# GpSimd port-hold adds before the indirect row gathers and the row scatter-adds of the expert phase

A Trainium2 kernel in raw Bass, reviewed for correctness before it was run.

## The reference

~~~python
import math
import jax, jax.numpy as jnp
from jax import lax
import numpy as np
D_MODEL = 1024
BATCH = 1
SEQ = 2048
DEPTH = 1
MIX_WIDTH = D_MODEL
ATTN_WIDTH = MIX_WIDTH // 2
SSM_WIDTH = MIX_WIDTH - ATTN_WIDTH
N_ATTN_HEADS = 4
ATTN_HEAD_DIM = ATTN_WIDTH // (2 * N_ATTN_HEADS)
ATTN_VALUE_DIM = 2 * ATTN_HEAD_DIM
Q_BLOCK = 128
SSM_GROUP = 16
N_SSM_GROUPS = SSM_WIDTH // SSM_GROUP
SSM_STATE = 64
DT_MIN = 1e-3
DT_MAX = 1e-1
N_EXPERT_GROUPS = 4
EXPERTS_PER_GROUP = 8
N_EXPERTS = N_EXPERT_GROUPS * EXPERTS_PER_GROUP
TOP_K_INNER = 2
EXPERT_FF = 512
MOE_BLOCK = 128
IN_COLS = 3 * ATTN_WIDTH + SSM_WIDTH
RMS_EPS = 1e-6
kernel_name = "hymba_diffattn_s5_hiermoe_block"
def rmsnorm(x, gain):
    xf = x.astype(jnp.float32)
    y = xf * lax.rsqrt(jnp.mean(xf * xf, axis=-1, keepdims=True) + RMS_EPS) * gain.astype(jnp.float32)
    return y.astype(x.dtype)
def lambda_init_fn(layer_idx):
    return 0.8 - 0.6 * math.exp(-0.3 * layer_idx)
def alibi_slopes(n_heads):
    return jnp.asarray(2.0 ** (-8.0 * np.arange(1, n_heads + 1) / n_heads), dtype=jnp.float32)
def diff_attention(q, k, v, lam, subln_gain, lambda_init):
    b_, s_ = q.shape[:2]
    n_qblocks = s_ // Q_BLOCK
    scale = ATTN_HEAD_DIM ** -0.5
    qb = (q * scale).reshape(b_, n_qblocks, Q_BLOCK, N_ATTN_HEADS, 2, ATTN_HEAD_DIM)
    qb = qb.transpose(1, 0, 3, 4, 2, 5)
    kt = k.transpose(0, 2, 3, 1, 4)
    vt = v.transpose(0, 2, 1, 3)
    slopes = alibi_slopes(N_ATTN_HEADS)
    kpos = jnp.arange(s_)
    def block(args):
        q_blk, i = args
        qpos = i * Q_BLOCK + jnp.arange(Q_BLOCK)
        dist = (qpos[:, None] - kpos[None, :]).astype(jnp.float32)
        bias = jnp.where(dist >= 0, -slopes[:, None, None] * dist, -jnp.inf)
        scores = jnp.einsum('bhmqd,bhmkd->bhmqk', q_blk, kt).astype(jnp.float32)
        scores = scores + bias[None, :, None]
        p = jax.nn.softmax(scores, axis=-1)
        a = p[:, :, 0] - lam * p[:, :, 1]
        return jnp.einsum('bhqk,bhkv->bhqv', a.astype(vt.dtype), vt)
    o = lax.map(block, (qb, jnp.arange(n_qblocks)))
    o = o.transpose(1, 0, 3, 2, 4).reshape(b_, s_, N_ATTN_HEADS, ATTN_VALUE_DIM)
    o = rmsnorm(o, subln_gain) * (1.0 - lambda_init)
    return o.reshape(b_, s_, ATTN_WIDTH)
def s5_branch(u, lam_re, lam_im, log_dt, b_re, b_im, c_re, c_im, d_skip, w_glu, b_glu, ssm_gain):
    b_, s_ = u.shape[:2]
    f32 = jnp.float32
    uf = u.astype(f32).reshape(b_, s_, N_SSM_GROUPS, SSM_GROUP)
    lam = lax.complex(lam_re.astype(f32), lam_im.astype(f32))
    dt = jnp.exp(log_dt.astype(f32))[:, None]
    lam_bar = jnp.exp(lam * dt)
    b_c = lax.complex(b_re.astype(f32), b_im.astype(f32))
    b_bar = ((lam_bar - 1.0) / lam)[..., None] * b_c
    bu = jnp.einsum('gnc,bsgc->bsgn', b_bar, uf.astype(jnp.complex64))
    a = jnp.broadcast_to(lam_bar, bu.shape)
    def combine(left, right):
        a_l, b_l = left
        a_r, b_r = right
        return a_r * a_l, a_r * b_l + b_r
    _, states = lax.associative_scan(combine, (a, bu), axis=1)
    c_c = lax.complex(c_re.astype(f32), c_im.astype(f32))
    y = jnp.einsum('gcn,bsgn->bsgc', c_c, states).real + d_skip.astype(f32) * uf
    y = jax.nn.gelu(y.reshape(b_, s_, SSM_WIDTH))
    y = y * jax.nn.sigmoid(y @ w_glu.astype(f32) + b_glu.astype(f32))
    return rmsnorm(y, ssm_gain).astype(u.dtype)
def hier_moe(h, w_router_group, b_router_group, w_router_expert, b_router_expert, w_gate, w_up, w_down):
    n_tok = h.shape[0]
    hf = h.astype(jnp.float32)
    g_logits = hf @ w_router_group.astype(jnp.float32) + b_router_group.astype(jnp.float32)
    g_prob = jax.nn.softmax(g_logits, axis=-1)
    g_sel = jnp.argmax(g_logits, axis=-1)
    p_group = jnp.take_along_axis(g_prob, g_sel[:, None], axis=1)
    e_logits = (hf @ w_router_expert.astype(jnp.float32) + b_router_expert.astype(jnp.float32))
    e_logits = e_logits.reshape(n_tok, N_EXPERT_GROUPS, EXPERTS_PER_GROUP)
    e_in = jnp.take_along_axis(e_logits, g_sel[:, None, None], axis=1)[:, 0]
    e_prob = jax.nn.softmax(e_in, axis=-1)
    top_p, top_i = lax.top_k(e_prob, TOP_K_INNER)
    gates = p_group * top_p
    expert_id = g_sel[:, None] * EXPERTS_PER_GROUP + top_i
    n_assign = n_tok * TOP_K_INNER
    flat_e = expert_id.reshape(-1)
    flat_tok = jnp.repeat(jnp.arange(n_tok), TOP_K_INNER)
    flat_g = gates.reshape(-1)
    order = jnp.argsort(flat_e)
    se, stok, sg = flat_e[order], flat_tok[order], flat_g[order]
    counts = jnp.bincount(flat_e, length=N_EXPERTS)
    start = jnp.cumsum(counts) - counts
    padded = ((counts + MOE_BLOCK - 1) // MOE_BLOCK) * MOE_BLOCK
    pend = jnp.cumsum(padded)
    pstart = pend - padded
    dest = pstart[se] + (jnp.arange(n_assign) - start[se])
    n_rows = ((n_assign + N_EXPERTS * (MOE_BLOCK - 1) + MOE_BLOCK - 1) // MOE_BLOCK) * MOE_BLOCK
    n_blocks = n_rows // MOE_BLOCK
    rows = jnp.zeros((n_rows, h.shape[1]), h.dtype).at[dest].set(h[stok])
    block_e = jnp.minimum(jnp.searchsorted(pend, jnp.arange(n_blocks) * MOE_BLOCK, side='right'), N_EXPERTS - 1)
    def expert_block(args):
        xb, e = args
        hid = jax.nn.silu(xb @ w_gate[e]) * (xb @ w_up[e])
        return hid @ w_down[e]
    out = lax.map(expert_block, (rows.reshape(n_blocks, MOE_BLOCK, -1), block_e)).reshape(n_rows, -1)
    return jax.ops.segment_sum(out[dest] * sg[:, None].astype(out.dtype), stok, num_segments=n_tok)
def setup_inputs(seed: int = 0) -> dict:
    key = jax.random.key(seed)
    ks = jax.random.split(key, 32)
    f32 = jnp.float32
    L, D = DEPTH, D_MODEL
    nrm = lambda k, shape, s: jax.random.normal(k, shape, f32) * s
    n_idx = jnp.arange(SSM_STATE, dtype=f32)
    return {
        "x": jax.random.normal(ks[0], (BATCH, SEQ, D), f32),
        "norm_attn": 1.0 + nrm(ks[1], (L, D), 0.02),
        "w_in": nrm(ks[2], (L, D, IN_COLS), D ** -0.5),
        "lambda_q1": nrm(ks[3], (L, ATTN_HEAD_DIM), 0.1),
        "lambda_k1": nrm(ks[4], (L, ATTN_HEAD_DIM), 0.1),
        "lambda_q2": nrm(ks[5], (L, ATTN_HEAD_DIM), 0.1),
        "lambda_k2": nrm(ks[6], (L, ATTN_HEAD_DIM), 0.1),
        "attn_subln": 1.0 + nrm(ks[7], (L, ATTN_VALUE_DIM), 0.02),
        "ssm_lam_re": -0.5 + nrm(ks[8], (L, N_SSM_GROUPS, SSM_STATE), 0.01),
        "ssm_lam_im": math.pi * n_idx + nrm(ks[9], (L, N_SSM_GROUPS, SSM_STATE), 0.01),
        "ssm_log_dt": jax.random.uniform(ks[10], (L, N_SSM_GROUPS), f32, math.log(DT_MIN), math.log(DT_MAX)),
        "ssm_b_re": nrm(ks[11], (L, N_SSM_GROUPS, SSM_STATE, SSM_GROUP), (2 * SSM_GROUP) ** -0.5),
        "ssm_b_im": nrm(ks[12], (L, N_SSM_GROUPS, SSM_STATE, SSM_GROUP), (2 * SSM_GROUP) ** -0.5),
        "ssm_c_re": nrm(ks[13], (L, N_SSM_GROUPS, SSM_GROUP, SSM_STATE), (2 * SSM_STATE) ** -0.5),
        "ssm_c_im": nrm(ks[14], (L, N_SSM_GROUPS, SSM_GROUP, SSM_STATE), (2 * SSM_STATE) ** -0.5),
        "ssm_d": nrm(ks[15], (L, N_SSM_GROUPS, SSM_GROUP), 1.0),
        "w_glu": nrm(ks[16], (L, SSM_WIDTH, SSM_WIDTH), SSM_WIDTH ** -0.5),
        "b_glu": nrm(ks[17], (L, SSM_WIDTH), 0.01),
        "ssm_norm": 1.0 + nrm(ks[18], (L, SSM_WIDTH), 0.02),
        "w_out": nrm(ks[19], (L, MIX_WIDTH, D), MIX_WIDTH ** -0.5),
        "norm_moe": 1.0 + nrm(ks[20], (L, D), 0.02),
        "w_router_group": nrm(ks[21], (L, D, N_EXPERT_GROUPS), D ** -0.5),
        "b_router_group": nrm(ks[22], (L, N_EXPERT_GROUPS), 0.01),
        "w_router_expert": nrm(ks[23], (L, D, N_EXPERTS), D ** -0.5),
        "b_router_expert": nrm(ks[24], (L, N_EXPERTS), 0.01),
        "w_gate": nrm(ks[25], (L, N_EXPERTS, D, EXPERT_FF), D ** -0.5),
        "w_up": nrm(ks[26], (L, N_EXPERTS, D, EXPERT_FF), D ** -0.5),
        "w_down": nrm(ks[27], (L, N_EXPERTS, EXPERT_FF, D), EXPERT_FF ** -0.5),
        "norm_final": 1.0 + nrm(ks[28], (D,), 0.02),
    }
def reference(x, norm_attn, w_in, lambda_q1, lambda_k1, lambda_q2, lambda_k2, attn_subln,
              ssm_lam_re, ssm_lam_im, ssm_log_dt, ssm_b_re, ssm_b_im, ssm_c_re, ssm_c_im, ssm_d,
              w_glu, b_glu, ssm_norm, w_out, norm_moe, w_router_group, b_router_group,
              w_router_expert, b_router_expert, w_gate, w_up, w_down, norm_final):
    b_, s_, d_ = x.shape
    for l in range(DEPTH):
        h = rmsnorm(x, norm_attn[l])
        proj = h @ w_in[l]
        q = proj[..., :ATTN_WIDTH].reshape(b_, s_, N_ATTN_HEADS, 2, ATTN_HEAD_DIM)
        k = proj[..., ATTN_WIDTH:2 * ATTN_WIDTH].reshape(b_, s_, N_ATTN_HEADS, 2, ATTN_HEAD_DIM)
        v = proj[..., 2 * ATTN_WIDTH:3 * ATTN_WIDTH].reshape(b_, s_, N_ATTN_HEADS, ATTN_VALUE_DIM)
        u = proj[..., 3 * ATTN_WIDTH:]
        lam_init = lambda_init_fn(l)
        lam = (jnp.exp(jnp.sum(lambda_q1[l].astype(jnp.float32) * lambda_k1[l].astype(jnp.float32)))
               - jnp.exp(jnp.sum(lambda_q2[l].astype(jnp.float32) * lambda_k2[l].astype(jnp.float32)))
               + lam_init)
        attn_out = diff_attention(q, k, v, lam, attn_subln[l], lam_init)
        ssm_out = s5_branch(u, ssm_lam_re[l], ssm_lam_im[l], ssm_log_dt[l], ssm_b_re[l], ssm_b_im[l],
                            ssm_c_re[l], ssm_c_im[l], ssm_d[l], w_glu[l], b_glu[l], ssm_norm[l])
        x = x + jnp.concatenate([attn_out, ssm_out], axis=-1) @ w_out[l]
        h = rmsnorm(x, norm_moe[l]).reshape(b_ * s_, d_)
        x = x + hier_moe(h, w_router_group[l], b_router_group[l], w_router_expert[l], b_router_expert[l],
                         w_gate[l], w_up[l], w_down[l]).reshape(b_, s_, d_)
    return rmsnorm(x, norm_final)
_drawn_inputs = setup_inputs
def setup_inputs(seed=0):
    import zlib
    import numpy as np
    out = dict(_drawn_inputs(seed))
    spreads = {}
    factors = {'lambda_q1': 3.684,
     'lambda_k1': 2.846,
     'lambda_q2': 8.0,
     'attn_subln': 4.919,
     'ssm_lam_re': 8.0,
     'b_glu': 8.0,
     'ssm_norm': 4.341,
     'norm_moe': 4.752,
     'b_router_group': 5.578,
     'b_router_expert': 8.0,
     'norm_final': 2.738}
    for name, (base, spread) in spreads.items():
        noise = np.random.default_rng([zlib.crc32(name.encode()), seed]).standard_normal(out[name].shape)
        drawn = base * np.exp(spread * noise) if base else spread * noise
        out[name] = __import__('jax').numpy.asarray(drawn.astype(out[name].dtype))
    for name, factor in factors.items():
        out[name] = (out[name] * factor).astype(out[name].dtype)
    return out
~~~

## The kernel before

This version passed the check below.

Parts that the change does not touch are left out, as marked.

~~~python
from contextlib import ExitStack, contextmanager
import math
import numpy as np
import concourse.bass as bass
import concourse.mybir as mybir
F32 = mybir.dt.float32
I32 = mybir.dt.int32
F32R = mybir.dt.float32r
ALU = mybir.AluOpType
ACT = mybir.ActivationFunctionType
AX = mybir.AxisListType
P = 128
SEQ = 2048
D = 1024
KT = D // P
NT = SEQ // P
HEADS = 4
HD = 64
VD = 128
SW = 512
NG = 32
GC = 16
NS = 64
CH = 8
NCH = SEQ // CH
GB = 8
NB = NG // GB
BANK = 512
EPS = 1e-6
SLOPES = [2.0 ** (-8.0 * (h + 1) / HEADS) for h in range(HEADS)]
LAM_INIT = 0.8 - 0.6 * math.exp(-0.3 * 0)
NE = 32
NEG = 4
EPG = 8
FF = 512
NBLK = 64
PARTS = 4
PART = D // PARTS
QUAD = P // PARTS
MIN_BLK = 2 * SEQ // P
BIG = 3.0e38
KSLOTS = 5
EARLY = 3
META_ID = NBLK
META_BLOCKS, META_EXPERTS, META_LATER = (NBLK + NE + 1 + n for n in range(3))
META = NBLK + NE + 4
@contextmanager
def phase_semaphores(nc):
    taken = []
    def sem(name):
        taken.append(nc.alloc_semaphore(name=name))
# ... lines 52 to 55 left out
class Placed:
    KIB = 1024
# ... lines 58 to 126 left out
def norm_project_prepare(nc, ident, r8, shared, a, d):
    V, UU, Q, K = 2, 3, 0, 1
    HB = 4
    NHB = NG // HB
    RING = 12
    P1 = 2 * NT
    UNITS = 64
# ... lines 134 to 136 left out
    with ExitStack() as ctx:
        U = shared.U
# ... lines 139 to 141 left out
        bank = [ctx.enter_context(nc.psum_tensor(f"a_bank{i}", [P, BANK], F32)) for i in range(8)]
# ... lines 143 to 161 left out
        TT = sb("table_tmp", [P, 2, HB, NCH // 2])
# ... lines 163 to 201 left out
        WITH_TILE = 2
# ... lines 203 to 206 left out
        with nc.Block() as block:
# ... lines 208 to 683 left out
            def _(pe):
# ... lines 685 to 702 left out
                def batch(b):
# ... lines 704 to 712 left out
                    for g in range(HB):
                        G = b * HB + g
# ... lines 715 to 776 left out
def s5_groups(nc, ident, r8, shared, a, d):
    NP = NG // 2
    with ExitStack() as ctx:
# ... lines 780 to 783 left out
        bank = [ctx.enter_context(nc.psum_tensor(f"b_bank{i}", [P, BANK], F32)) for i in range(8)]
# ... lines 785 to 798 left out
        with nc.Block() as block:
# ... lines 800 to 826 left out
            def _(dve):
                for p in range(NP):
# ... lines 829 to 845 left out
                    for e in range(2):
                        G = 2 * p + e
# ... lines 848 to 854 left out
            def _(act):
                def gelu(p):
                    act.wait_ge(y_done, p + 1)
                    for e in range(2):
                        G = 2 * p + e
# ... lines 860 to 884 left out
            def _(pe):
# ... lines 886 to 908 left out
                def outputs(p):
# ... lines 910 to 918 left out
                    for e in range(2):
                        G = 2 * p + e
# ... lines 921 to 936 left out
def s5_gate(nc, ident, ones, shared, srs, a, d):
    HALF = CH
    with ExitStack() as ctx:
# ... lines 940 to 943 left out
        bank = [ctx.enter_context(nc.psum_tensor(f"g_bank{i}", [P, BANK], F32)) for i in range(8)]
# ... lines 945 to 963 left out
        with nc.Block() as block:
# ... lines 965 to 1068 left out
            def _(pe):
# ... lines 1070 to 1078 left out
                def sums(t):
                    pe.wait_ge(added, 3 * (t + 1))
                    for i in range(4):
                        last = pe.matmul(bank[7][:, 4 * t + i:4 * t + i + 1], total[:, t % 2, i * P:(i + 1) * P], ones[:, 0:1],
                                         start=True, stop=True)
                    last.then_inc(sum_done, 1)
# ... lines 1085 to 1105 left out
def attention(nc, ident, ones, shared, oT, wo, a, d):
    UN = HEADS * NT
    SLOTS = 6
    FIRST_HELD, SECOND_HELD = 4, 2
    LATER = 3
    GRP = 4
# ... lines 1112 to 1116 left out
    NORM_AT = [(h + 1) * NT + LATER + 2 for h in range(HEADS - 1)]
    HEAD_T_AT = {n + 2 + t: (h, 2 * t) for h, n in enumerate(NORM_AT) for t in range(2)}
    with ExitStack() as ctx:
# ... lines 1120 to 1122 left out
        bank = [ctx.enter_context(nc.psum_tensor(f"c_bank{i}", [P, BANK], F32)) for i in range(8)]
# ... lines 1124 to 1126 left out
        S = at("scores", [P, FIRST_HELD, SEQ], 52), at("scores_second", [P, SECOND_HELD, SEQ], 52 + 8 * FIRST_HELD)
# ... lines 1128 to 1355 left out
def out_projection(nc, ident, ones, oT, wo_first, srs, logits, const, a, d):
    W = NEG + NE
    under = lambda name: nc.alloc_sbuf_tensor_at(name, [P, KT, BANK], F32R, offset=nc.sbuf_base - KT * BANK * 4)
    with ExitStack() as ctx:
        hTl = under("h2T_lo")
        sb = lambda name, shape, dt=F32: ctx.enter_context(nc.sbuf_tensor(name, shape, dt))
        sem = ctx.enter_context(phase_semaphores(nc))
        bank = [ctx.enter_context(nc.psum_tensor(f"d_bank{i}", [P, BANK], F32)) for i in range(8)]
# ... lines 1364 to 1390 left out
        GR = 4
# ... lines 1392 to 1395 left out
        with nc.Block() as block:
# ... lines 1397 to 1429 left out
            def _(pool):
                const.fill(pool, ones)
            @block.scalar
            def _(act):
# ... lines 1434 to 1610 left out
class RouteConstants:
    def __init__(self, nc, ctx, sem):
        sb = lambda name, shape, dt=F32: ctx.enter_context(nc.sbuf_tensor(name, shape, dt))
# ... lines 1614 to 1616 left out
        self.step = sem("constant_step")
    def fill(self, pool, ones):
        ints = self.count[:].bitcast(I32)
        pool.iota(ints[:, 0:NT], pattern=[[P, NT]], base=0, channel_multiplier=1).then_inc(self.step, 1)
# ... lines 1621 to 1631 left out
        pool.tensor_scalar(self.thr[:], self.count[:, 0:NT], float(P), None, ALU.mult).then_inc(self.step, 1)
        pool.affine_select(out=self.earlier[:], in_=ones[:], pattern=[[1, P]], compare_op=ALU.is_gt, fill=0.0,
                           base=0, channel_multiplier=-1).then_inc(self.step, 1)
        pool.wait_ge(self.step, 10)
def route(nc, ident, ones, logits, const, ids, gate_ids, meta, store, a, d):
    W = NEG + NE
    with ExitStack() as ctx:
        sb = lambda name, shape, dt=F32: ctx.enter_context(nc.sbuf_tensor(name, shape, dt))
        sem = ctx.enter_context(phase_semaphores(nc))
        bank = [ctx.enter_context(nc.psum_tensor(f"r_bank{i}", [P, BANK], F32)) for i in range(4)]
# ... lines 1642 to 1655 left out
        A = sb("assigned", [P, 2, NT, NEG, EPG])
        M = sb("assigned_any", [P, NT, NE], F32R)
# ... lines 1658 to 1668 left out
        primed, spare_st, gates_done, gates_st = (sem(n) for n in ("primed", "spare_rows_stored", "gates_done", "gates_stored"))
        raw, whi, wlo, halves = store.raw, store.hi, store.lo, store.halves
        w_in, hi_done, lo_done = store.w_in, store.hi_done, store.lo_done
        with nc.Block() as block:
            @block.sync
            def _(sp):
                for w in range(2):
                    for i in range(2):
                        sp.dma_start(raw[w][:, halves[i]], store.source(a, w, slice(0, 1), i)).then_inc(w_in[w][i], 16)
                sp.wait_ge(gates_done, 1)
                sp.dma_start(d["gates"][0:2 * SEQ].rearrange("(t p k) o -> p t (k o)", p=P, k=2), gates[:]).then_inc(gates_st, 16)
                sp.wait_ge(gates_st, 16)
            @block.gpsimd
            def _(pool):
                for i in range(2):
                    pool.dma_start(raw[2][:, halves[i]], store.source(a, 2, slice(0, 1), i)).then_inc(w_in[2][i], 16)
                pool.memset(store.out[:], 0.0).then_inc(primed, 1)
                pool.wait_ge(primed, 1)
                pool.dma_start(d["x1"][SEQ:SEQ + P], store.out[:]).then_inc(store.out_st, 16)
                pool.dma_start(d["h2"][SEQ:SEQ + P], store.out[:]).then_inc(spare_st, 16)
                pool.dma_start(d["gates"][2 * SEQ:].rearrange("(p k) o -> p (k o)", k=2), store.out[:, 0:2]).then_inc(spare_st, 16)
                pool.memset(store.spare[:, 0:1], 0.0).then_inc(store.hh_done, 1)
                pool.memset(store.spare[:, 1:2], 0.0).then_inc(store.hl_done, 1)
                pool.memset(store.spare[:, 2:3], 0.0).then_inc(store.d_used, 2)
                pool.wait_ge(store.out_st, 16)
                pool.wait_ge(spare_st, 32)
                pool.wait_ge(ids_ready, 1)
                store.gather(pool, ones, ids, d, 0)
            @block.scalar
            def _(act):
# ... lines 1699 to 1712 left out
            def _(pe):
                pe.wait_ge(any_ready, 1)
                m = M[:].rearrange("p t e -> p (t e)")
                pe.matmul(bank[1][:], ones[:].bitcast(F32R), m, start=True, stop=True).then_inc(total_done, 1)
                pe.matmul(bank[0][:], const.earlier[:], m, start=True, stop=False)
                for t in range(NT - 1):
                    last = pe.matmul(bank[0][:, (t + 1) * NE:NT * NE].rearrange("p (t e) -> p t e", e=NE), ones[:].bitcast(F32R),
                                     M[:, t:t + 1].to_broadcast([P, NT - 1 - t, NE]), start=False, stop=t == NT - 2)
                last.then_inc(pref_done, 1)
# ... lines 1722 to 1733 left out
            def _(dve):
                step = Step(dve, r_step)
                Lg, Le = logits[:, :, 0:NEG], logits[:, :, NEG:W]
                wide = lambda t, n: t.to_broadcast([P, NT, n])
                def first_max(val, n, mxt, idx, out, tmp):
                    step(dve.tensor_reduce(mxt[:], val, AX.X, ALU.max))
                    step(dve.tensor_tensor(tmp[:], val, wide(mxt[:], n), ALU.is_ge))
                    cnt = count[:, 0:n].rearrange("p (o n) -> p o n", o=1).to_broadcast([P, NT, n])
                    step(dve.scalar_tensor_tensor(tmp[:], tmp[:], -64.0, cnt, ALU.mult, ALU.add))
                    step(dve.tensor_reduce(idx[:], tmp[:], AX.X, ALU.min))
                    step(dve.tensor_tensor(out[:], tmp[:], wide(idx[:], n), ALU.is_equal))
                first_max(Lg, NEG, gmax, gidx, goh, g_eq)
                dve.tensor_tensor(gex[:], Lg, wide(gmax[:], NEG), ALU.subtract).then_inc(exp_in, 1)
                for g in range(NEG):
                    o = wide(goh[:, :, g:g + 1], EPG)
                    e = Le[:, :, g * EPG:(g + 1) * EPG]
                    if g == 0:
                        step(dve.tensor_tensor(ein[:], e, o, ALU.mult))
                    else:
                        step(dve.tensor_tensor(etmp[:], e, o, ALU.mult))
                        step(dve.tensor_tensor(ein[:], ein[:], etmp[:], ALU.add))
                first_max(ein[:], EPG, m1, i1, oh1, etmp)
                dve.tensor_tensor(eex[:], ein[:], wide(m1[:], EPG), ALU.subtract).then_inc(exp_in, 1)
                dve.wait_ge(exp_in, 2)
                step(dve.scalar_tensor_tensor(ein[:], oh1[:], -BIG, ein[:], ALU.mult, ALU.add))
                first_max(ein[:], EPG, m2, i2, oh2, etmp)
                dve.tensor_tensor(p2[:], m2[:], m1[:], ALU.subtract).then_inc(exp_in, 1)
                for k, oh in enumerate((oh1, oh2)):
                    g4 = goh[:].rearrange("p t (g o) -> p t g o", o=1).to_broadcast([P, NT, NEG, EPG])
                    e4 = oh[:].rearrange("p t (o e) -> p t o e", o=1).to_broadcast([P, NT, NEG, EPG])
                    step(dve.tensor_tensor(A[:, k], g4, e4, ALU.mult))
                Ak = [A[:, k].rearrange("p t g e -> p t (g e)") for k in range(2)]
                dve.tensor_tensor(M[:], Ak[0], Ak[1], ALU.add).then_inc(any_ready, 1)
                dve.wait_ge(exp_done, 3)
                step(dve.tensor_reduce(gsum[:], gex[:], AX.X, ALU.add))
                step(dve.tensor_reduce(esum[:], eex[:], AX.X, ALU.add))
                step(dve.tensor_tensor(gsum[:], gsum[:], esum[:], ALU.mult))
                step(dve.reciprocal(gates[:, :, 0], gsum[:, :, 0]))
                dve.tensor_tensor(gates[:, :, 1], gates[:, :, 0], p2[:, :, 0], ALU.mult).then_inc(gates_done, 1)
                dve.wait_ge(hi_done[0], 1)
                dve.tensor_tensor(wlo[0][:, halves[0]], raw[0][:, halves[0]], whi[0][:, halves[0]], ALU.subtract).then_inc(lo_done[0], 1)
                dve.wait_ge(total_done, 1)
                step(dve.tensor_reduce(total[:], bank[1][:].rearrange("p (t e) -> p e t", e=NE), AX.X, ALU.add))
                step(dve.tensor_tensor(big[:], total[:].rearrange("p (e o) -> p e o", o=1).to_broadcast([P, NE, NT]),
                                       thr[:].rearrange("p (o j) -> p o j", o=1).to_broadcast([P, NE, NT]), ALU.is_gt))
                step(dve.tensor_reduce(nblk[:], big[:], AX.X, ALU.add))
                step(dve.tensor_scalar(nblk[:, 0:1], nblk[:, 0:1], 1.0, None, ALU.max))
                step(dve.tensor_tensor_scan(pend[:], ones[:, 0:NE], nblk[:], 0.0, ALU.mult, ALU.add))
                step(dve.tensor_tensor(sbase[:], pend[:], nblk[:], ALU.subtract))
                step(dve.tensor_scalar(sbase[:], sbase[:], float(P), None, ALU.mult))
                dve.wait_ge(pref_done, 1)
                step(dve.tensor_tensor(rank[:], bank[0][:].rearrange("p (t e) -> p t e", e=NE), sbase[:].rearrange("p (o e) -> p o e", o=1).to_broadcast([P, NT, NE]), ALU.add))
                step(dve.tensor_scalar(filled[:], nblk[:], 0.0, None, ALU.is_gt))
                step(dve.tensor_tensor_scan(order[:], ones[:, 0:NE], filled[:], 0.0, ALU.mult, ALU.add))
                step(dve.tensor_scalar(below[:, 0], pend[:], tok[:, 0:1], None, ALU.is_le))
                step(dve.tensor_tensor(below[:, 0], below[:, 0], filled[:], ALU.mult))
                step(dve.tensor_scalar(below[:, 1], order[:], tok[:, 0:1], None, ALU.is_le))
                dve.tensor_reduce(per_row[:], below[:], AX.X, ALU.add).then_inc(facts_ready, 1)
                for k in range(2):
                    step(dve.tensor_tensor(at_rank[:], Ak[k], rank[:], ALU.mult))
                    step(dve.tensor_reduce(df[:], at_rank[:], AX.X, ALU.add))
                    step(dve.tensor_copy(dest[:, k], df[:, :, 0]))
                    step(dve.tensor_scalar(place_i[:, k, 0], dest[:, k], P - 1, None, ALU.bitwise_and))
                    step(dve.tensor_scalar(place_i[:, k, 1], dest[:, k], 7, None, ALU.logical_shift_right))
                    step(dve.tensor_copy(place[:, k], place_i[:, k]))
                    for h in range(2):
                        ts = slice(8 * h, 8 * h + 8)
                        along = lambda t, n: t.rearrange("p (t o) -> p t o", o=1).to_broadcast([P, 8, n])
                        every = lambda t, n: t.rearrange("p (o n) -> p o n", o=1).to_broadcast([P, 8, n])
                        step(dve.tensor_tensor(is_block[:], every(count[:, 0:NBLK], NBLK), along(place[:, k, 1, ts], NBLK), ALU.is_equal))
                        dve.tensor_tensor(at_row[:, k, ts], every(count[:], P), along(place[:, k, 0, ts], P), ALU.is_equal).then_inc(slots_ready, 1)
                        dve.tensor_tensor(at_block[:, k, ts], is_block[:], along(pair[:, k, ts], NBLK), ALU.mult).then_inc(slots_ready, 1)
                        dve.wait_ge(slots_ready, 4 * k + 2 * h + 2)
                dve.wait_ge(facts_psum, 1)
                step(dve.tensor_copy(bf[0:1, META_BLOCKS:META_BLOCKS + 1], pend[0:1, NE - 1:NE]))
                step(dve.tensor_copy(bf[0:1, META_EXPERTS:META_EXPERTS + 1], order[0:1, NE - 1:NE]))
                step(dve.tensor_scalar(df[0:1, 0], order[0:1, NE - 1:NE], -1.0, None, ALU.add))
                step(dve.tensor_scalar(bf[0:1, 0:NBLK], bank[3][0:1, 0:NBLK], df[0:1, 0, 0:1], None, ALU.min))
                step(dve.tensor_scalar(bf[0:1, META_LATER:META], pend[0:1, NE - 1:NE], -1.0, None, ALU.add))
                step(dve.tensor_scalar(bf[0:1, META_ID:META_ID + NE + 1], bank[3][0:1, P:P + NE + 1], float(NE - 1), None, ALU.min))
                step(dve.tensor_copy(meta[0:1], bf[0:1]))
                dve.wait_ge(ids_psum, 1)
                step(dve.tensor_scalar(unfilled[:], bank[2][:, 0:NBLK], 0.0, spare_pair[:, 0:1], ALU.is_equal, ALU.mult))
                step(dve.scalar_tensor_tensor(gate_ids[:], bank[2][:, 0:NBLK], -1.0, unfilled[:], ALU.add, ALU.add))
                dve.tensor_scalar(ids[:, 0:NBLK], gate_ids[:], 1, None, ALU.logical_shift_right).then_inc(ids_ready, 1)
                dve.wait_ge(ids_ready, 1)
class ExpertStore:
    def __init__(self, nc, ctx, sem):
        sb = lambda name, shape, dt=F32: ctx.enter_context(nc.sbuf_tensor(name, shape, dt))
        names = ("gate", "up", "down")
        self.raw = [sb(f"w_{n}_raw", [P, KT * FF]) for n in names]
        self.hi = [sb(f"w_{n}_hi", [P, KT * FF], F32R) for n in names]
        self.lo = [sb(f"w_{n}_lo", [P, KT * FF], F32R) for n in names]
        self.out, self.spare = sb("rows_out", [P, D]), sb("spare", [P, 4])
        self.w_in = [[sem(f"w_{n}_in{i}") for i in range(2)] for n in names]
        self.hi_done = [sem(f"w_{n}_hi_done") for n in names]
        self.lo_done = [sem(f"w_{n}_lo_done") for n in names]
        self.out_st, self.hh_done, self.hl_done, self.d_used = (
            sem(n) for n in ("rows_stored", "hidT_hi_done", "hidT_lo_done", "d_used"))
        self.idx, self.hold, self.x = sb("idx", [P, 1], I32), sb("hold", [P, 1]), sb("rows_in", [P, D])
        self.part_idx = sb("part_idx", [P, PARTS], I32)
        self.idx_set, self.x_in = sem("idx_set"), sem("rows_in_s")
        self.halves = [slice(0, KT * FF // 2), slice(KT * FF // 2, KT * FF)]
    def gather(self, pool, ones, ids, d, b):
        pool.tensor_copy(self.idx[:], ids[:, bass.ds(b, 1)]).then_inc(self.idx_set, 1)
        pool.wait_ge(self.idx_set, b + 1)
        pool.tensor_tensor(self.hold[:], ones[:, 0:1], ones[:, 1:2], ALU.add)
        pool.indirect_dma_start(self.x[:], None, d["h2"], bass.IndirectOffsetOnAxis(ap=self.idx[:], axis=0)).then_inc(self.x_in, 16)
    def gather_parts(self, pool, d):
        for r in range(PARTS):
            pool.indirect_dma_start(self.x[:, r * PART:(r + 1) * PART], None, d["h2"].rearrange("r (f c) -> (r f) c", f=PARTS),
                                    bass.IndirectOffsetOnAxis(ap=self.part_idx[:, r:r + 1], axis=0)).then_inc(self.x_in, 16)
    def source(self, a, w, e, i):
        k = FF // P if w == 2 else KT
        return a[("w_gate", "w_up", "w_down")[w]][0, e].rearrange("o (p k) n -> p (o k n)", k=k)[:, self.halves[i]]
def experts(nc, ident, ones, const, ids, gate_ids, meta, store, a, d):
    with ExitStack() as ctx:
        sb = lambda name, shape, dt=F32: ctx.enter_context(nc.sbuf_tensor(name, shape, dt))
        sem = ctx.enter_context(phase_semaphores(nc))
        bank = [ctx.enter_context(nc.psum_tensor(f"m_bank{i}", [P, BANK], F32)) for i in range(8)]
        G, U, XT, HT, DN, PI = bank[0], bank[1], bank[2:4], bank[4], bank[5:7], bank[7]
        FT = FF // P
        raw, whi, wlo, out, halves = store.raw, store.hi, store.lo, store.out, store.halves
        w_in, hi_done, lo_done = store.w_in, store.hi_done, store.lo_done
        out_st, hh_done, hl_done, d_used = store.out_st, store.hh_done, store.hl_done, store.d_used
        to_idx, gate_idx = (sb(n, [P, 1], I32) for n in ("to_idx", "gate_idx"))
        gate = sb("slot_gate", [P, 1])
        hold, x, last_copy = store.hold, store.x, sb("last_copy", [P, 1])
        xT, xh, xl = sb("rows_T", [P, KT, P]), sb("rows_T_hi", [P, KT, P], F32R), sb("rows_T_lo", [P, KT, P], F32R)
        pick, ids_f, quad_i, quad = sb("row_of_quad", [P, PARTS, PARTS, QUAD]), sb("slot_ids_f", [P, NBLK]), sb("quad_i", [P, 1], I32), sb("quad", [P, 1])
        part_ids = sb("part_ids", [P, (NBLK + 1) * PARTS], I32)
        sil, hid = sb("silu", [P, FF]), sb("hidden", [P, FF])
        hh, hl = sb("hidden_T_hi", [P, FT, P], F32R), sb("hidden_T_lo", [P, FT, P], F32R)
        x_in = store.x_in
        gate_in, part_ready, slot_ready = (sem(n) for n in ("slot_gate_in", "part_idx_set", "slot_idx_set"))
        g_done, u_done, d_done, silu_done, hid_done = (sem(n) for n in ("g_done", "u_done", "d_done", "silu_done", "hid_done"))
        xT_psum, turned, xh_done, xl_done, hT_psum = (sem(n) for n in ("rT_psum", "rows_turned", "rT_hi_done", "rT_lo_done", "hidT_psum"))
        pick_set, part_psum, part_set = (sem(n) for n in ("row_of_quad_set", "part_ids_psum", "part_ids_set"))
        with nc.Block() as block:
            blocks = lambda eng: eng.value_load(meta[0:1, META_BLOCKS:META_BLOCKS + 1], min_val=MIN_BLK, max_val=NBLK - 1)
            later = lambda eng: eng.value_load(meta[0:1, META_LATER:META_LATER + 1], min_val=MIN_BLK - 1, max_val=NBLK - 2)
            place = lambda eng, b: eng.value_load(meta[0:1, bass.ds(b, 1)], min_val=0, max_val=NE - 1)
            expert = lambda eng, o: eng.value_load(meta[0:1, bass.ds(META_ID + o, 1)], min_val=0, max_val=NE - 1)
            def load(eng, w, e, i):
                eng.dma_start(raw[w][:, halves[i]], store.source(a, w, bass.ds(e, 1), i)).then_inc(w_in[w][i], 16)
            @block.sync
            def _(sp):
                n = sp.value_load(meta[0:1, META_EXPERTS:META_EXPERTS + 1], min_val=1, max_val=NE)
                sp.wait_ge(x_in, 16)
                with sp.Fori(1, n) as o:
                    e = expert(sp, o)
                    for w in range(2):
                        for i in range(2):
                            sp.wait_ge(lo_done[w], 2 * o - 1 + i)
                            load(sp, w, e, i)
            @block.gpsimd
            def _(pool):
                def gather_gate():
                    pool.indirect_dma_start(gate[:], None, d["gates"], bass.IndirectOffsetOnAxis(ap=gate_idx[:], axis=0)).then_inc(gate_in, 16)
                def add_rows(set_by, used):
                    pool.wait_ge(slot_ready, set_by)
                    pool.wait_ge(d_used, used)
                    pool.indirect_dma_start(d["x1"], bass.IndirectOffsetOnAxis(ap=to_idx[:], axis=0), out[:], None,
                                            compute_op=ALU.add).then_inc(out_st, 16)
                pool.wait_ge(slot_ready, 1)
                gather_gate()
                second = expert(pool, 1)
                pool.wait_ge(xT_psum, 2)
                store.gather(pool, ones, ids, d, 1)
                pool.wait_ge(part_ready, 1)
                pool.wait_ge(xT_psum, 4)
                store.gather_parts(pool, d)
                for i in range(2):
                    pool.wait_ge(lo_done[2], 1 + i)
                    load(pool, 2, second, i)
                with pool.Fori(0, later(pool) - 1) as j:
                    past, now = place(pool, j), place(pool, j + 1)
                    e = expert(pool, now + 1)
                    pool.wait_ge(turned, 2 * j + 2)
                    pool.wait_ge(part_ready, j + 2)
                    store.gather_parts(pool, d)
                    add_rows(2 * j + 3, 2 * j + 4)
                    gather_gate()
                    with where_below(nc, pool, past, now):
                        for i in range(2):
                            pool.wait_ge(lo_done[2], 2 * now + 1 + i)
                            load(pool, 2, e, i)
                end = later(pool)
                add_rows(2 * end + 1, 2 * end + 2)
                gather_gate()
                add_rows(2 * end + 2, 2 * end + 4)
                final = place(pool, end - 1)
                for i in range(2):
                    pool.wait_ge(w_in[2][i], 16 * final + 32)
                pool.wait_ge(out_st, 16 * end + 32)
            @block.scalar
            def _(act):
                def split_hi(w, order, i):
                    act.wait_ge(w_in[w][i], 16 * order + 16)
                    act.activation(whi[w][:, halves[i]], raw[w][:, halves[i]], ACT.Copy).then_inc(hi_done[w], 1)
                def first_rows_hi(h, want):
                    act.wait_ge(xT_psum, want)
                    act.activation(xh[:, 4 * h:4 * h + 4], XT[h][:].rearrange("p (k t) -> p k t", k=4), ACT.Copy).then_inc(xh_done, 1)
                def rows_hi(h, want):
                    act.wait_ge(turned, want)
                    act.activation(xh[:, 4 * h:4 * h + 4], xT[:, 4 * h:4 * h + 4], ACT.Copy).then_inc(xh_done, 1)
                def hidden_hi(want):
                    act.wait_ge(hT_psum, want)
                    act.activation(hh[:], HT[:].rearrange("p (k t) -> p k t", k=FT), ACT.Copy).then_inc(hh_done, 1)
                def out_half(h, b):
                    act.wait_ge(d_done, 2 * b + h + 1)
                    if h == 0:
                        act.wait_ge(gate_in, 16 * b + 16)
                        act.wait_ge(out_st, 16 * b + 16)
                    act.activation(out[:, h * BANK:(h + 1) * BANK], DN[h][:], ACT.Copy, scale=gate[:, 0:1]).then_inc(d_used, 1)
                act.preload_act_table(ACT.Silu)
                first_rows_hi(0, 1)
                first_rows_hi(1, 2)
                first, second = place(act, 0), place(act, 1)
                act.wait_ge(g_done, 1)
                act.activation(sil[:], G[:], ACT.Silu).then_inc(silu_done, 1)
                with where_below(nc, act, first, second):
                    split_hi(0, second, 0)
                    split_hi(0, second, 1)
                first_rows_hi(0, 3)
                first_rows_hi(1, 4)
                with where_below(nc, act, first, second):
                    act.wait_ge(u_done, 1)
                    split_hi(1, second, 0)
                    split_hi(1, second, 1)
                with act.Fori(0, later(act)) as j:
                    before, now, order = place(act, j), place(act, j + 1), place(act, j + 2)
                    hidden_hi(j + 1)
                    act.wait_ge(g_done, j + 2)
                    act.wait_ge(hid_done, j + 1)
                    act.activation(sil[:], G[:], ACT.Silu).then_inc(silu_done, 1)
                    with where_below(nc, act, now, order):
                        split_hi(0, order, 0)
                        split_hi(0, order, 1)
                    act.wait_ge(u_done, j + 2)
                    rows_hi(0, 2 * j + 1)
                    rows_hi(1, 2 * j + 2)
                    with where_below(nc, act, now, order):
                        split_hi(1, order, 0)
                    out_half(0, j)
                    with where_below(nc, act, now, order):
                        split_hi(1, order, 1)
                    out_half(1, j)
                    with where_below(nc, act, before, now):
                        split_hi(2, now, 0)
                        split_hi(2, now, 1)
                end = later(act)
                hidden_hi(end + 1)
                out_half(0, end)
                out_half(1, end)
                act.activation(last_copy[:], ones[:, 0:1], ACT.Copy)
            @block.vector
            def _(dve):
                def split_lo(w, order, i):
                    dve.wait_ge(hi_done[w], 2 * order + 1 + i)
                    dve.tensor_tensor(wlo[w][:, halves[i]], raw[w][:, halves[i]], whi[w][:, halves[i]],
                                      ALU.subtract).then_inc(lo_done[w], 1)
                def first_rows_lo(h, want):
                    dve.wait_ge(xh_done, want)
                    dve.tensor_tensor(xl[:, 4 * h:4 * h + 4], XT[h][:].rearrange("p (k t) -> p k t", k=4), xh[:, 4 * h:4 * h + 4],
                                      ALU.subtract).then_inc(xl_done, 1)
                def rows_lo(h, want):
                    dve.wait_ge(xh_done, want)
                    dve.tensor_tensor(xl[:, 4 * h:4 * h + 4], xT[:, 4 * h:4 * h + 4], xh[:, 4 * h:4 * h + 4],
                                      ALU.subtract).then_inc(xl_done, 1)
                def turn(h):
                    dve.transpose(xT[:, 4 * h:4 * h + 4].rearrange("p k (r i) -> p r k i", r=PARTS),
                                  x[:].rearrange("p (r j k) -> p r k j", r=PARTS, k=KT)[:, :, 4 * h:4 * h + 4]).then_inc(turned, 1)
                def part_rows():
                    dve.memset(part_ids[:, NBLK * PARTS:], 0)
                    dve.tensor_copy(pick[:], ident[:].rearrange("p (r o i) -> p r o i", r=PARTS, o=1).to_broadcast([P, PARTS, PARTS, QUAD])).then_inc(pick_set, 1)
                    dve.tensor_copy(ids_f[:], ids[:, 0:NBLK]).then_inc(pick_set, 1)
                    dve.tensor_copy(quad_i[:], const.tok[:, 0:1]).then_inc(pick_set, 1)
                    dve.wait_ge(pick_set, 3)
                    dve.tensor_scalar(quad_i[:], quad_i[:], 5, None, ALU.logical_shift_right).then_inc(pick_set, 1)
                    dve.wait_ge(pick_set, 4)
                    dve.tensor_copy(quad[:], quad_i[:]).then_inc(pick_set, 1)
                    dve.wait_ge(pick_set, 5)
                    dve.wait_ge(part_psum, 1)
                    dve.tensor_scalar(part_ids[:, 0:NBLK * PARTS].rearrange("p (b r) -> p b r", r=PARTS), PI[:, 0:PARTS * NBLK].rearrange("p (r b) -> p b r", r=PARTS),
                                      float(PARTS), quad[:, 0:1], ALU.mult, ALU.add).then_inc(part_set, 1)
                    dve.wait_ge(part_set, 1)
                    part_index(2)
                def part_index(b):
                    dve.tensor_copy(store.part_idx[:], part_ids[:, bass.ds(b * PARTS, PARTS)]).then_inc(part_ready, 1)
                def slot_index(b, of_rows):
                    if of_rows:
# ... lines 2026 to 2151 left out
def finish(nc, a, d, out):
    R = 6
    with ExitStack() as ctx:
        sb = lambda name, shape, dt=F32: ctx.enter_context(nc.sbuf_tensor(name, shape, dt))
# ... lines 2156 to 2202 left out
def hybrid_layer(nc, a, out):
    dram = lambda name, shape, dt=F32: nc.dram_tensor(name, shape, dt, kind="Internal").ap()
# ... lines 2205 to 2214 left out
    with ExitStack() as ctx:
        sem = ctx.enter_context(phase_semaphores(nc))
        ident = ctx.enter_context(nc.sbuf_tensor("ident", [P, P], F32))
        r8 = ctx.enter_context(nc.sbuf_tensor("r8", [P, NG], F32))
# ... lines 2219 to 2227 left out
        ones = ctx.enter_context(nc.sbuf_tensor("ones", [P, P], F32))
        ones_set = sem("ones_set")
        with nc.Block() as block:
            @block.vector
            def _(dve):
                dve.memset(ones[:], 1.0).then_inc(ones_set, 1)
                dve.wait_ge(ones_set, 1)
        srs = ctx.enter_context(nc.sbuf_tensor("ssm_rstd", [P, NT], F32))
        shared = Shared(nc, sem)
        norm_project_prepare(nc, ident, r8, shared, a, d)
        s5_groups(nc, ident, r8, shared, a, d)
        s5_gate(nc, ident, ones, shared, srs, a, d)
        logits = ctx.enter_context(nc.sbuf_tensor("logits", [P, NT, NEG + NE], F32))
        const = RouteConstants(nc, ctx, sem)
        with nc.sbuf_tensor("attn_T", [P, HEADS, SEQ], F32) as oT, nc.sbuf_tensor("w_out_first", [P, KT, BANK], F32) as wo:
            attention(nc, ident, ones, shared, oT, wo, a, d)
            out_projection(nc, ident, ones, oT, wo, srs, logits, const, a, d)
        ids = ctx.enter_context(nc.sbuf_tensor("slot_ids", [P, NBLK], I32))
        gate_ids = ctx.enter_context(nc.sbuf_tensor("slot_gate_ids", [P, NBLK], I32))
        meta = ctx.enter_context(nc.sbuf_tensor("block_meta", [P, META], I32))
        with ExitStack() as held, phase_semaphores(nc) as expert_sem:
            store = ExpertStore(nc, held, expert_sem)
            route(nc, ident, ones, logits, const, ids, gate_ids, meta, store, a, d)
            experts(nc, ident, ones, const, ids, gate_ids, meta, store, a, d)
        finish(nc, a, d, out)
_INS = [
# ... lines 2254 to 2258 left out
_OUTS = [((1, 2048, 1024), 'float32')]
def kernel(**inputs):
# ... lines 2261 to 2266 left out
    for name in _INS:
        v = _np.ascontiguousarray(inputs[name])
        arrays[f"in_{name}_dram"] = v
        aps[name] = nc.dram_tensor(f"in_{name}_dram", v.shape, _mybir.dt.from_np(v.dtype), kind="ExternalInput").ap()
    shape, dtype = _OUTS[0]
    out = nc.dram_tensor("out_0_dram", shape, _mybir.dt.from_np(_np.dtype(dtype)), kind="ExternalOutput").ap()
# ... lines 2273 to 2276 left out
~~~

## The change

The expert phase issues indirect DMAs from GpSimd, and `gather` already puts a tiny two-input add into `hold` in front of its DMA. The change gives the quarter-row gathers in `gather_parts` and the accumulating scatter in `add_rows` the same leading add. The add reads two SBUF operands, so it has to get the SBUF interface shared with VectorE before descriptor generation begins. The data path, the waits and the increments are meant to stay as they were.

~~~diff
--- before.py
+++ after.py
@@ -1838,9 +1838,10 @@
         pool.tensor_copy(self.idx[:], ids[:, bass.ds(b, 1)]).then_inc(self.idx_set, 1)
         pool.wait_ge(self.idx_set, b + 1)
         pool.tensor_tensor(self.hold[:], ones[:, 0:1], ones[:, 1:2], ALU.add)
         pool.indirect_dma_start(self.x[:], None, d["h2"], bass.IndirectOffsetOnAxis(ap=self.idx[:], axis=0)).then_inc(self.x_in, 16)
-    def gather_parts(self, pool, d):
+    def gather_parts(self, pool, ones, d):
+        pool.tensor_tensor(self.hold[:], ones[:, 0:1], ones[:, 1:2], ALU.add)
         for r in range(PARTS):
             pool.indirect_dma_start(self.x[:, r * PART:(r + 1) * PART], None, d["h2"].rearrange("r (f c) -> (r f) c", f=PARTS),
                                     bass.IndirectOffsetOnAxis(ap=self.part_idx[:, r:r + 1], axis=0)).then_inc(self.x_in, 16)
     def source(self, a, w, e, i):
@@ -1892,8 +1893,9 @@
                     pool.indirect_dma_start(gate[:], None, d["gates"], bass.IndirectOffsetOnAxis(ap=gate_idx[:], axis=0)).then_inc(gate_in, 16)
                 def add_rows(set_by, used):
                     pool.wait_ge(slot_ready, set_by)
                     pool.wait_ge(d_used, used)
+                    pool.tensor_tensor(hold[:], ones[:, 0:1], ones[:, 1:2], ALU.add)
                     pool.indirect_dma_start(d["x1"], bass.IndirectOffsetOnAxis(ap=to_idx[:], axis=0), out[:], None,
                                             compute_op=ALU.add).then_inc(out_st, 16)
                 pool.wait_ge(slot_ready, 1)
                 gather_gate()
@@ -1901,18 +1903,18 @@
                 pool.wait_ge(xT_psum, 2)
                 store.gather(pool, ones, ids, d, 1)
                 pool.wait_ge(part_ready, 1)
                 pool.wait_ge(xT_psum, 4)
-                store.gather_parts(pool, d)
+                store.gather_parts(pool, ones, d)
                 for i in range(2):
                     pool.wait_ge(lo_done[2], 1 + i)
                     load(pool, 2, second, i)
                 with pool.Fori(0, later(pool) - 1) as j:
                     past, now = place(pool, j), place(pool, j + 1)
                     e = expert(pool, now + 1)
                     pool.wait_ge(turned, 2 * j + 2)
                     pool.wait_ge(part_ready, j + 2)
-                    store.gather_parts(pool, d)
+                    store.gather_parts(pool, ones, d)
                     add_rows(2 * j + 3, 2 * j + 4)
                     gather_gate()
                     with where_below(nc, pool, past, now):
                         for i in range(2):
~~~

## The check

The check is the build for the chip, then a run in the instruction-level simulator with its race detector on. The run must end, and the outputs must be finite and agree with the reference within bounds. The ways it can end:

A. it passes
B. a data race: two accesses to the same memory (SBUF, PSUM or DRAM) that nothing orders, a PSUM bank conflict among them
C. a semaphore race: a wait that different increments can meet, or an increment or clear that is not ordered with a wait and can change what the wait sees
D. deadlock or hang: instructions wait on each other for ever, whether the build finds the cycle, the simulator stops, or the run times out
E. NaN or inf turns up in an output or on the way
F. wrong values: finite, but they differ from the reference by more than the check allows
G. a read of memory that was never written or still holds another tile's data, or an access out of bounds
H. the build refuses the kernel: no space, an operand or instruction that the hardware rules do not allow, or a check of the builder such as low-precision accumulation
I. the chip stops the program with an error

## The review, before the run

**Scope.** Only the GpSimd stream changes. The new instruction writes `hold` ([P, 1]) and reads `ones[:, 0:1]` and `ones[:, 1:2]`. It carries no increment.

**Build and signature.** Both calls now pass `ones`, and both call sites are visible. `hold` in `experts` is `store.hold`, bound before `add_rows` runs. Operands, dtype and engine match the add already in `gather`, and nothing touches PSUM. Safe.

**Waits before the DMAs.** In `add_rows` the add sits after `pool.wait_ge(d_used, used)` and before the DMA. In the loop, `gather_parts` follows `turned >= 2j+2` and `part_ready >= j+2`. The DMAs keep their place behind the same waits, as in `gather`, which passed with this order. Safe.

**Counts.** `x_in` still gains 16 from each `gather` and 64 from each `gather_parts`. `out_st` gains 16 per `add_rows`. `gate_in`, `slot_ready`, `d_used` and `turned` are untouched. No new wait exists, so no new cycle can form.

**Values and initialisation.** `ones` is filled in its own block before every phase. `hold` always becomes 2.0, and no visible code reads it. No numeric change and no unwritten read.

**Ordering of the writes to `hold`.** This place deserves the least trust. Before the change there were two writes: `gather(0)` in `route` and `gather(1)` in `experts`. Between them stands `tensor_copy(self.idx...).then_inc(self.idx_set, 1)` and then `wait_ge(self.idx_set, b + 1)`. That copy follows the first add on the same engine, so its completion covers the add. The two writes were ordered.

The new writes have no such fence:

- `gather(1)` to the first `gather_parts`: the waits are `part_ready >= 1` and `xT_psum >= 4`. The only link is indirect, through the gather DMA's `x_in` and TensorE, and it holds only if that DMA's completion also vouches for the earlier add.
- Trip j, `gather_parts` to `add_rows`: the waits are `slot_ready >= 2j+3` and `d_used >= 2j+4`. With the 2 preset in `route`, `d_used = 2j+4` means block j's two output halves are done. For j = 0 the values are 3 and 4. The visible producers are VectorE index work and ScalarE `out_half(…, j)`. Neither appears to depend on the gather just issued.
- `add_rows` of trip j to `gather_parts` of trip j+1: `turned >= 2j+4` depends on the gather of trip j, not on the scatter or the add before it.

So the same four bytes per partition are written repeatedly by GpSimd instructions with no completion wait between them. On silicon each Q7 core rewrites its own partitions in its own order with the same value, so the result is harmless. The open question is whether the race detector accepts program order on one engine for write after write.

The existing code suggests that it does not:

- `dve.wait_ge(exp_in, 2)` stands between a VectorE read of `ein` and VectorE's rewrite of it.
- `dve.wait_ge(slots_ready, 4 * k + 2 * h + 2)` protects `is_block` in the same way.
- The three dummy GpSimd memsets in `route` use separate columns, `store.spare[:, 0:1]`, `[:, 1:2]` and `[:, 2:3]`, where one column would do if rewrites were free.
- No visible non-TensorE code rewrites a buffer on one engine without a semaphore path.

The counter-argument is that an in-order engine lands its writes in order, and a detector could exempt that case. An unseen use of `hold` in the omitted VectorE or TensorE code would only add to the risk.

**Other buffers.** `x`, `part_idx`, `to_idx`, `out` and `gate` keep their previous ordering. For them the extra add can only cause delay.

Chances: A 0.36, B 0.58, C 0.01, D 0.02, E 0.005, F 0.01, G 0.005, H 0.005, I 0.005.

Forecast: B.

## The result

The version failed with a data race.

~~~text
RaceCondition: Single-core race (core 0)
WRITE(hold) without proper synchronization with prior op WRITE(hold) which is Pool instruction #138, but this WRITE is only synchronized with Pool instructions through #137.
Prior Instruction I-13305 :  PL TensorTensor wait:S[idx_set]>=2 out=[dt.float32@hold_set:[[1, 128], [1, 1]]] in=[dt.float32@ones_set:[[128, 128], [1, 1]], dt.float32@ones_set+1:[[128, 128], [1, 1]]] op=AluOpType.add 
Current Instruction I-13311 :  PL TensorTensor wait:S[rT_psum]>=4 out=[dt.float32@hold_set:[[1, 128], [1, 1]]] in=[dt.float32@ones_set:[[128, 128], [1, 1]], dt.float32@ones_set+1:[[128, 128], [1, 1]]] op=AluOpType.add 
~~~

## The repair

A later version passed the same check. Against the failing version:

~~~diff
--- before.py
+++ after.py
@@ -1827,26 +1827,28 @@
         self.out, self.spare = sb("rows_out", [P, D]), sb("spare", [P, 4])
         self.w_in = [[sem(f"w_{n}_in{i}") for i in range(2)] for n in names]
         self.hi_done = [sem(f"w_{n}_hi_done") for n in names]
         self.lo_done = [sem(f"w_{n}_lo_done") for n in names]
         self.out_st, self.hh_done, self.hl_done, self.d_used = (
             sem(n) for n in ("rows_stored", "hidT_hi_done", "hidT_lo_done", "d_used"))
         self.idx, self.hold, self.x = sb("idx", [P, 1], I32), sb("hold", [P, 1]), sb("rows_in", [P, D])
         self.part_idx = sb("part_idx", [P, PARTS], I32)
         self.idx_set, self.x_in = sem("idx_set"), sem("rows_in_s")
+        self.paused, self.pauses = sb("paused", [P, 1]), sem("pauses")
         self.halves = [slice(0, KT * FF // 2), slice(KT * FF // 2, KT * FF)]
     def gather(self, pool, ones, ids, d, b):
         pool.tensor_copy(self.idx[:], ids[:, bass.ds(b, 1)]).then_inc(self.idx_set, 1)
         pool.wait_ge(self.idx_set, b + 1)
         pool.tensor_tensor(self.hold[:], ones[:, 0:1], ones[:, 1:2], ALU.add)
         pool.indirect_dma_start(self.x[:], None, d["h2"], bass.IndirectOffsetOnAxis(ap=self.idx[:], axis=0)).then_inc(self.x_in, 16)
-    def gather_parts(self, pool, ones, d):
-        pool.tensor_tensor(self.hold[:], ones[:, 0:1], ones[:, 1:2], ALU.add)
+    def pause(self, pool, ones, by=1):
+        pool.tensor_tensor(self.paused[:], ones[:, 0:1], ones[:, 1:2], ALU.add).then_inc(self.pauses, by)
+    def gather_parts(self, pool, d):
         for r in range(PARTS):
             pool.indirect_dma_start(self.x[:, r * PART:(r + 1) * PART], None, d["h2"].rearrange("r (f c) -> (r f) c", f=PARTS),
                                     bass.IndirectOffsetOnAxis(ap=self.part_idx[:, r:r + 1], axis=0)).then_inc(self.x_in, 16)
     def source(self, a, w, e, i):
         k = FF // P if w == 2 else KT
         return a[("w_gate", "w_up", "w_down")[w]][0, e].rearrange("o (p k) n -> p (o k n)", k=k)[:, self.halves[i]]
 def experts(nc, ident, ones, const, ids, gate_ids, meta, store, a, d):
     with ExitStack() as ctx:
         sb = lambda name, shape, dt=F32: ctx.enter_context(nc.sbuf_tensor(name, shape, dt))
@@ -1885,51 +1887,55 @@
                     e = expert(sp, o)
                     for w in range(2):
                         for i in range(2):
                             sp.wait_ge(lo_done[w], 2 * o - 1 + i)
                             load(sp, w, e, i)
             @block.gpsimd
             def _(pool):
                 def gather_gate():
                     pool.indirect_dma_start(gate[:], None, d["gates"], bass.IndirectOffsetOnAxis(ap=gate_idx[:], axis=0)).then_inc(gate_in, 16)
-                def add_rows(set_by, used):
+                def add_rows(set_by, used, pauses):
+                    pool.wait_ge(store.pauses, pauses)
                     pool.wait_ge(slot_ready, set_by)
                     pool.wait_ge(d_used, used)
-                    pool.tensor_tensor(hold[:], ones[:, 0:1], ones[:, 1:2], ALU.add)
+                    store.pause(pool, ones)
                     pool.indirect_dma_start(d["x1"], bass.IndirectOffsetOnAxis(ap=to_idx[:], axis=0), out[:], None,
                                             compute_op=ALU.add).then_inc(out_st, 16)
                 pool.wait_ge(slot_ready, 1)
                 gather_gate()
                 second = expert(pool, 1)
                 pool.wait_ge(xT_psum, 2)
                 store.gather(pool, ones, ids, d, 1)
                 pool.wait_ge(part_ready, 1)
                 pool.wait_ge(xT_psum, 4)
-                store.gather_parts(pool, ones, d)
+                store.pause(pool, ones, 2)
+                store.gather_parts(pool, d)
                 for i in range(2):
                     pool.wait_ge(lo_done[2], 1 + i)
                     load(pool, 2, second, i)
                 with pool.Fori(0, later(pool) - 1) as j:
                     past, now = place(pool, j), place(pool, j + 1)
                     e = expert(pool, now + 1)
+                    pool.wait_ge(store.pauses, 2 * j + 2)
                     pool.wait_ge(turned, 2 * j + 2)
                     pool.wait_ge(part_ready, j + 2)
-                    store.gather_parts(pool, ones, d)
-                    add_rows(2 * j + 3, 2 * j + 4)
+                    store.pause(pool, ones)
+                    store.gather_parts(pool, d)
+                    add_rows(2 * j + 3, 2 * j + 4, 2 * j + 3)
                     gather_gate()
                     with where_below(nc, pool, past, now):
                         for i in range(2):
                             pool.wait_ge(lo_done[2], 2 * now + 1 + i)
                             load(pool, 2, e, i)
                 end = later(pool)
-                add_rows(2 * end + 1, 2 * end + 2)
+                add_rows(2 * end + 1, 2 * end + 2, 2 * end)
                 gather_gate()
-                add_rows(2 * end + 2, 2 * end + 4)
+                add_rows(2 * end + 2, 2 * end + 4, 2 * end + 1)
                 final = place(pool, end - 1)
                 for i in range(2):
                     pool.wait_ge(w_in[2][i], 16 * final + 32)
                 pool.wait_ge(out_st, 16 * end + 32)
             @block.scalar
             def _(act):
                 def split_hi(w, order, i):
                     act.wait_ge(w_in[w][i], 16 * order + 16)
                     act.activation(whi[w][:, halves[i]], raw[w][:, halves[i]], ACT.Copy).then_inc(hi_done[w], 1)
~~~

## Which parts matter

Each of these was run through the same check:

- only the part of the repair at lines 1836 to 1836 (from `self.halves = [slice(0, KT * FF // 2), slice(KT * FF // 2, KT * FF)]`) of the failing version: failed with a data race, as before

## Why

**The fault.** The change makes `hold` a buffer that GpSimd writes many times, with an instruction that carries no increment: `pool.tensor_tensor(self.hold[:], ones[:, 0:1], ones[:, 1:2], ALU.add)`. Nothing can wait for that add itself.

The reported pair is the first new write and the last old one, both before the loop:

1. `store.gather(pool, ones, ids, d, 1)` copies into `idx` with `.then_inc(self.idx_set, 1)`, waits for `idx_set` to reach 2, and writes `hold`. This is I-13305, Pool instruction #138, shown with `wait:S[idx_set]>=2`.
2. The gather DMA is issued. Then come `pool.wait_ge(part_ready, 1)` and `pool.wait_ge(xT_psum, 4)`.
3. The first `gather_parts` writes `hold` again. This is I-13311, shown with `wait:S[rT_psum]>=4`; `rT_psum` is the name under `xT_psum`.

The tool credits the second write with Pool work "only … through #137". By position, #137 is the `idx` copy, the last Pool instruction here whose completion Pool waited for. The add is one later.

There may be an indirect path from the gather's `x_in` through TensorE to `xT_psum`; the TensorE code is left out. Even so, the message shows no credit for the add. That fits a DMA that is issued after the add but does not wait for it to complete.

The earlier version passed because its two visible writes to `hold` were separated by the second `idx` copy. That copy follows the first add on Pool, and its completion is awaited.

**The repair.** The new adds go to their own buffer through `pause`, which ends in `.then_inc(self.pauses, by)`. Every later pause is preceded by a wait for all earlier ones:

- The pause before the loop adds 2. It is the first write to `paused`, so it needs no wait.
- Trip j waits for 2j+2 and pauses, giving 2j+3. `add_rows` waits for 2j+3 and pauses, giving 2j+4, which is what trip j+1 waits for.
- The loop makes `end - 1` trips, so the count is then 2·end. The last two calls wait for 2·end and 2·end+1.

The fresh buffer matters because the adds in `gather` still write `hold` without an increment. With `hold` kept, the first pause would still follow an add that nothing covers (not run). The semaphore orders the repeated writes to `paused`.

This is real completion ordering, not a way round the detector, though it protects a value that no visible line reads.

**What the runs decide.** The allocation line for `paused` and `pauses` alone fails as before, as expected of names nobody uses. The other parts were not run apart, so buffer, increments and waits are not separated. The opening increment of 2 looks like a choice that gives the 2j+2 form; an increment of 1 with every target lowered by one should do as well (not run). Restoring the parameter list of `gather_parts` only follows from moving the add out.

**Not settled.** The message shows one pair. Whether the loop's pairs, or the last two `add_rows` calls, would also be reported is not shown. Lines that might use `hold` elsewhere are left out.

## On a chip

Probably no harm: both writes put 2.0 into the same bytes, no visible code reads `hold`, and the Trainium skill's "GPSIMD Engine Reference" says each Q7 core serves its own 16 partitions and starts the next instruction after finishing its share of the last. This is reasoned from that page and the code; no chip run is shown.

## The review in hindsight

The review was right, in letter and in cause. The deciding step was to compare the old writes to `hold`, fenced by the `idx_set` copy, with the new ones: "The new writes have no such fence". It also listed the very pair that the tool reported, `gather(1)` to the first `gather_parts`.

It left one condition open there: the link "holds only if that DMA's completion also vouches for the earlier add". The code had a hint. In `route`, `pool.wait_ge(primed, 1)` stands between the Pool memset of `store.out` and the Pool DMA that reads it, and `gather` waits for `idx_set` before its own DMA. Code that already fences a Pool-issued DMA against Pool compute suggests that the DMA does not imply the compute is complete.

Closing that would have put the first pair, the earliest in the stream, at the head of the suspects, and might have supported a somewhat higher chance than 0.58, though the loop pairs already listed did not depend on it. For the other half, whether rewrites on one engine need ordering, it argued fairly from the existing waits and from the three separate `spare` columns.

## What to carry to other kernels

When a dummy or timing instruction off TensorE is copied to new places, treat its scratch output as a real buffer: list every write to it and find the completion wait, explicit drain or draining barrier between each two, loop trips included. Program order on one engine did not satisfy the race detector here, even for equal values that no visible line reads. Check whether a later wait follows from the completion of the add or of a later compute instruction on that engine; here a wait reached after a DMA issued behind the add did not count.
